# A change to a kernel

A Trainium2 kernel in Tile. Each change is traced through the code before it is run; then its result is given, and at the end why.

## The inputs

From the reference program:

~~~python
D_MODEL = 1024
BATCH = 1
SEQ = 512
DEPTH = 1
HEAD_DIM = 64
RWKV_HEADS = 6
RWKV_W = RWKV_HEADS * HEAD_DIM
D_DECAY_LORA = 64
D_AAA_LORA = 64
D_GATE_LORA = 128
RWKV_SPLITS = (RWKV_W, RWKV_W, RWKV_W, D_DECAY_LORA, D_AAA_LORA, D_GATE_LORA)
RWKV_COLS = sum(RWKV_SPLITS)
GN_EPS = 64e-5
NSA_Q_HEADS = 6
NSA_KV_GROUPS = 2
NSA_Q_PER_KV = NSA_Q_HEADS // NSA_KV_GROUPS
NSA_W = NSA_Q_HEADS * HEAD_DIM
NSA_KV_W = NSA_KV_GROUPS * HEAD_DIM
NSA_N_BRANCH = 3
NSA_SPLITS = (NSA_W,) + (NSA_KV_W,) * 6 + (NSA_Q_HEADS * NSA_N_BRANCH,)
NSA_COLS = sum(NSA_SPLITS)
CMP_LEN = 32
CMP_STRIDE = 16
CMP_HIDDEN = 128
SEL_LEN = 64
SEL_TOPK = 16
WINDOW = 512
Q_BLOCK = 64
FORCED_BONUS = 1e3
NEG_INF = -1e30
S5_GROUPS = 16
S5_CH = 16
S5_W = S5_GROUPS * S5_CH
S5_STATE = 64
DT_MIN = 0.001
DT_MAX = 0.1
D_MIX = RWKV_W + NSA_W + S5_W
N_IN = RWKV_COLS + NSA_COLS + S5_W
D_FF = 2816
CONV_W = 3
PLE_DIM = 256
NORM_EPS = 1e-6
kernel_name = "hybrid_rwkv7_nsa_s5_sandwich_block"
~~~

The reference program's inputs, by name, type and shape:

~~~text
x: float32 [1, 512, 1024]
p: float32 [1, 1, 512, 256]
pre_mix_norm: float32 [1, 1024]
post_mix_norm: float32 [1, 1024]
pre_ffn_norm: float32 [1, 1024]
post_ffn_norm: float32 [1, 1024]
w_in: float32 [1, 1024, 2834]
w_out: float32 [1, 1024, 1024]
shift_mu: float32 [1, 1408]
rw_w0: float32 [1, 384]
rw_w2: float32 [1, 64, 384]
rw_a0: float32 [1, 384]
rw_a2: float32 [1, 64, 384]
rw_g2: float32 [1, 128, 384]
rw_k_k: float32 [1, 384]
rw_k_a: float32 [1, 384]
rw_r_k: float32 [1, 384]
rw_gn_w: float32 [1, 384]
rw_gn_b: float32 [1, 384]
cmp_pe_k: float32 [1, 32, 64]
cmp_pe_v: float32 [1, 32, 64]
cmp_w1_k: float32 [1, 2048, 128]
cmp_w2_k: float32 [1, 128, 64]
cmp_w1_v: float32 [1, 2048, 128]
cmp_w2_v: float32 [1, 128, 64]
s5_lam_re: float32 [1, 16, 64]
s5_lam_im: float32 [1, 16, 64]
s5_log_dt: float32 [1, 16]
s5_b_re: float32 [1, 16, 64, 16]
s5_b_im: float32 [1, 16, 64, 16]
s5_c_re: float32 [1, 16, 16, 64]
s5_c_im: float32 [1, 16, 16, 64]
s5_d: float32 [1, 256]
s5_w_glu: float32 [1, 256, 512]
w_up: float32 [1, 1024, 5632]
conv_w: float32 [1, 3, 5632]
conv_b: float32 [1, 5632]
w_down: float32 [1, 2816, 1024]
w_ple: float32 [1, 256, 1024]
ple_norm: float32 [1, 1024]
w_ple_gate: float32 [1, 1024, 1024]
~~~

## The kernel

This version passes the check below. Parts that the changes do not touch are left out, as marked.

~~~python
import itertools
import math
from contextlib import ExitStack
import numpy as np
import concourse.bass as bass
import concourse.tile as tile
from concourse import mybir
F32 = mybir.dt.float32
F32R = mybir.dt.float32r
BF16 = mybir.dt.bfloat16
AF = mybir.ActivationFunctionType
OP = mybir.AluOpType
AX = mybir.AxisListType
T = 512
D = 1024
NT = T // 128
# ... lines 17 to 19 left out
C = 64
# ... lines 21 to 26 left out
TWO_PI = 2 * math.pi
PI_A = 6.28125
PI_B = 0.0019350051879882812
PI_C = float(np.float32(TWO_PI - PI_A - PI_B))
# ... lines 31 to 38 stand in the diff
CF = {}
_o = 0
for _n, _w in _CF:
    CF[_n] = (_o, _o + _w)
# ... lines 43 to 46 left out
for _n, _w in [("mu", 11), ("w0", 3), ("a0", 3), ("kk", 3), ("ka", 3), ("rk", 3), ("gnw", 3), ("gnb", 3), ("lre", 8), ("lim", 8), ("ldt", 8), ("pe", 32), ("conv", 44 * 4)]:
# ... lines 48 to 56 left out
def shape_constants():
# ... lines 58 to 63 left out
    r = p[:, None] % C
    t = np.arange(C)[None, :]
    lo, strict, incl = p[:, None] < C, r < t, r <= t
    put("m256", np.concatenate([incl, np.where(lo, -1.0, 1.0) * strict, np.where(lo, 1.0, -1.0) * strict, incl], 1))
# ... lines 68 to 72 left out
    for t in range(NT):
        d = (128 * t + p)[:, None] - (16 * n + 31)[None, :]
        dc.append(np.where(d >= 0, -8.0 * d, -4e33))
# ... lines 76 to 81 left out
def z_columns():
    r, k, v, wl, gl0 = 0, 384, 768, 1152, 1280
    q, kc, vc, ks, vs, kw, vw, gl, u = 1408, 1792, 1920, 2048, 2176, 2304, 2432, 2560, 2578
# ... lines 85 to 90 left out
    for h in range(3):
        m.append(np.concatenate([a(q + 64 * h, q + 64 * h + 64), a(q + 64 * (h + 3), q + 64 * (h + 3) + 64)]))
# ... lines 93 to 147 left out
class Plan:
# ... lines 149 to 151 left out
        self.hist, self.last, self.base, self.slots, self.ev = {}, {}, {}, {}, {}
# ... lines 153 to 158 left out
        live = self.slots.setdefault(key, [])
# ... lines 160 to 165 left out
    def _region(a):
# ... lines 167 to 171 left out
        lo = off % pitch if pitch else off
# ... lines 173 to 204 left out
    def op(self, e, name, f, args, kw):
# ... lines 206 to 247 left out
        for a, w in [(a, False) for a in ins] + [(a, True) for a in outs]:
            nm, p0, p1, f0, f1 = self._region(a)
            hs = self.hist.setdefault(nm, [])
# ... lines 251 to 256 left out
    def add(self, gen, prio=1, after=0.0):
        self.streams.append([gen, prio, after, "PE", None])
    def signal(self, name):
        self.ev[name] = self.end
    def run(self):
        while self.streams:
            best = None
            for s in self.streams:
                t = s[2]
                if s[4] is not None:
                    if s[4] not in self.ev:
                        continue
                    t = max(t, self.ev[s[4]])
# ... lines 270 to 272 left out
            assert best, "streams wait for each other: " + str([s[4] for s in self.streams])
# ... lines 274 to 293 left out
def body(nc, tc, ctx, A, dbg=None):
    ctx.enter_context(tc.manual_schedule())
    pl = Plan(nc)
    pe, act, dve, pool, sync = pl.PE, pl.ACT, pl.DVE, pl.POOL, pl.SP
    cst = ctx.enter_context(tc.tile_pool(name="cst", bufs=1))
    big = ctx.enter_context(tc.tile_pool(name="big", bufs=1))
    wst = ctx.enter_context(tc.tile_pool(name="wst", bufs=1))
    smp = ctx.enter_context(tc.tile_pool(name="smp", bufs=1))
    dr = ctx.enter_context(tc.tile_pool(name="dr", bufs=1, space=bass.MemoryType.DRAM))
    tp = ctx.enter_context(tc.tile_pool(name="tp", bufs=1))
    psp = ctx.enter_context(tc.tile_pool(name="psp", bufs=1, space=bass.MemoryType.PSUM))
# ... lines 305 to 307 left out
    tt, stt, ts_ = dve.tensor_tensor, dve.scalar_tensor_tensor, dve.tensor_scalar
    mul, add, sub = OP.mult, OP.add, OP.subtract
    def t2(name, shape=(128, 512), dt=F32):
        return pl.alloc("t", NMT, tp.tile(list(shape), dt, name=name, tag="t", bufs=NMT))
    def sm(name, shape, n=2):
        return pl.alloc("s_" + name, n, smp.tile(shape, F32, name=name, tag=name, bufs=n))
    def ps(tag, shape=(128, 512), name="ps"):
        return pl.alloc(tag, PB[tag], psp.tile(list(shape), F32, name=name, tag=tag, bufs=PB[tag]))
    turn = itertools.cycle("zsrrzsrr")
    def psx():
        return ps(next(turn))
    def wtile(tag, name, dt=F32, shape=(128, 1024)):
        return pl.alloc(tag, WB[tag], wst.tile(list(shape), dt, name=name, tag=tag, bufs=WB[tag]))
# ... lines 321 to 327 stand in the diff
            sync.dma_start(x_t[h], A["x"][128 * t:128 * t + 128, halves[h]])
        return x_t
    def gain_row(n):
        r = [t2("grow") for _ in range(2)]
        a, b = ROWS[n]
        for h in range(2):
            sync.dma_start(r[h], A["rows"][None, a + 512 * h:a + 512 * h + 512].to_broadcast([128, 512]))
# ... lines 335 to 340 left out
    sync.dma_start(cf, A["cf"])
    xt += [load_x(t) for t in range(1, NT)]
    sync.dma_start(cols, A["cols"])
# ... lines 344 to 350 left out
    def rsqrt(out, in_, scale, eps, w=1):
        tmp = sm("rsq_t", [128, w])
        ts_(tmp, in_, scale, eps, op0=mul, op1=add)
        pool.tensor_tensor(out, tmp, mhalf[:, :w], op=OP.pow)
    def split(src, hi, lo):
        copy(hi, src)
        tt(lo, src, hi.bitcast(F32), op=sub)
    def fetch(src, n=1024):
        wf = wtile("wf", "wf")
        sync.dma_start(wf[:, :n], src)
        return wf, n
# ... lines 362 to 366 left out
    def feed(srcs):
        it = iter(srcs)
        q, r = [], []
        def more():
            s = next(it, None)
            if s is not None:
                q.append(fetch(*s) if isinstance(s, tuple) else fetch(s))
        for _ in range(3):
            more()
        if q:
            r.append(wsplit(q.pop(0)))
        while r:
            more()
# ... lines 380 to 404 left out
    def pairT(name):
        return (big.tile([128, KT, T], F32R, name=name + "H", tag="TH", bufs=1),
                big.tile([128, KT, T], F32R, name=name + "L", tag="TL", bufs=1))
    XH, XL = pairT("X")
    def premix(t):
# ... lines 410 to 414 left out
        yield from to_T(xt[t], XH, XL, t, lambda: ps("r"))
        pl.signal(("x", t))
    Z = {}
    def then(gen, name):
        yield from gen
        pl.signal(name)
    def z_stream(names, evac):
        srcs = [A["w_z"][ZT[n]].rearrange("p k c -> p (k c)") for n in names]
        wt = A["w_tok"].rearrange("p k c -> p (k c)")
        ch = [range(0, 3), range(3, 6), range(6, 8)] if "tok" in evac else []
        for ks in ch:
            srcs.append((wt[:, TOKW * ks[0]:TOKW * (ks[-1] + 1)], TOKW * len(ks)))
        w = feed(srcs)
        for t in range(NT):
            yield ("ev", ("x", t))
        for i, n in enumerate(names):
            if i > 1:
                yield ("ev", ("z", i - 2))
# ... lines 433 to 439 left out
            pl.add(then(evac[n](n, p), ("z", i)), 0, pl.end)
        if ch:
            for i in (1, 2):
                yield ("ev", ("z", len(names) - i))
            acc = [ps("z"), ps("z"), ps("r"), ps("r")]
            for ks in ch:
                wh, wl = next(w)
                for t in range(NT):
# ... lines 448 to 452 left out
            pl.add(evac["tok"](acc), 0, pl.end)
        Z["M"] = pairT("M")
        pl.signal("z")
    S = {}
    def exp_of_tanh(out, t, tmp):
# ... lines 458 to 471 stand in the diff
        exp_of_tanh(dt, dt, den)
        for _ in range(4):
            dve.tensor_mul(dt, dt, dt)
        lr, th = f("lr"), f("th")
# ... lines 476 to 489 left out
        for a, b in ((0, 17), (17, NANG)):
# ... lines 491 to 501 left out
            sn.append(si)
            cs.append(co)
# ... lines 504 to 512 left out
        S["cos"], S["sin"] = cs[1], sn[1]
# ... lines 514 to 516 left out
        S["rho"] = rho
# ... lines 518 to 527 left out
        dve.tensor_mul(fre, fre, den)
        dve.tensor_mul(fim, pi[:, :, 1], lre)
        dve.tensor_mul(tmp, am, lim)
        dve.tensor_sub(fim, fim, tmp)
# ... lines 532 to 538 stand in the diff
        tt(u, bc(fre), raw["b_im"], op=mul)
# ... lines 540 to 546 stand in the diff
            for i in range(4):
                gg = 4 * q + i
                sh = [128, 8, 16]
                ar = pr[:, gg, 9:17][:, :, None].to_broadcast(sh)
                ai = pi[:, gg, 9:17][:, :, None].to_broadcast(sh)
                br = bbr[:, gg][:, None, :].to_broadcast(sh)
                bi = bbi[:, gg][:, None, :].to_broadcast(sh)
# ... lines 554 to 558 left out
            tt(wi, wi, wr, op=add)
            tt(wr, u, v, op=sub)
            yield
            for ri, w in ((0, wr), (1, wi)):
# ... lines 563 to 579 stand in the diff
                bi = raw["c_im"][:, gg][:, None, :].to_broadcast(sh)
                tt(u[:, i], ar, br, op=mul)
                tt(v[:, i], ai, bi, op=mul)
                tt(cr[:, i], ar, bi, op=mul)
                tt(ci[:, i], ai, br, op=mul)
# ... lines 585 to 593 stand in the diff
            pp = [ps("s"), ps("s")]
            for i in range(4):
                gg = 4 * half + i
# ... lines 597 to 605 stand in the diff
                dg = sm("dgd", [16, 4, 16])
                h0 = 8 * g2 + 4 * half
                tt(dg, ident[0:16, 0:16][:, None, :].to_broadcast([16, 4, 16]),
                   dd[:, h0:h0 + 4][:, :, None].to_broadcast([16, 4, 16]), op=mul)
# ... lines 610 to 612 left out
        for j in range(8):
            pool.dma_start(WT[16 * j:16 * j + 16, :, 16 * j:128], kd_[:, :, 0:128 - 16 * j])
        S["WT"] = WT
    def s5_u(n, p):
        m = int(n[1])
        if m == 0:
            S["ud"] = dr.tile([256, 512], F32, name="ud")
        ut = t2("ut", (128, 8, 64))
        copy(ut, p.rearrange("p (c j) -> p j c", j=8))
        yield "POOL"
# ... lines 623 to 632 stand in the diff
        yield
        E = []
        for ri in range(2):
            p = ps("s")
# ... lines 637 to 643 stand in the diff
            yield
        er, ei = E
        co, si, rho = S["cos"], S["sin"], S["rho"]
        a, b, xr, xi = (t2(n, (128, 8, 64)) for n in ("ra", "rb", "xr", "xi"))
        fl = lambda z: z.rearrange("p g c -> p (g c)")
        tt(a, er, co, op=mul)
        tt(b, ei, si, op=mul)
        tt(a, a, b, op=add)
        yield "DVE"
        dve.tensor_tensor_scan(fl(xr), fl(rho), fl(a), 0.0, op0=mul, op1=add)
        tt(a, ei, co, op=mul)
        tt(b, er, si, op=mul)
        yield "DVE"
        tt(a, a, b, op=sub)
        dve.tensor_tensor_scan(fl(xi), fl(rho), fl(a), 0.0, op0=mul, op1=add)
        yield "DVE"
        Xr, Xi = t2("Xr", (128, 8, 64)), t2("Xi", (128, 8, 64))
        l, r = slice(0, 63), slice(1, 64)
        for X_ in (Xr, Xi):
            pool.memset(X_[:, :, 0:1], 0.0)
        tt(a[:, :, l], xr[:, :, l], co[:, :, l], op=mul)
        tt(b[:, :, l], xi[:, :, l], si[:, :, l], op=mul)
        tt(Xr[:, :, r], a[:, :, l], b[:, :, l], op=sub)
        yield "DVE"
        tt(a[:, :, l], xr[:, :, l], si[:, :, l], op=mul)
        tt(b[:, :, l], xi[:, :, l], co[:, :, l], op=mul)
        tt(Xi[:, :, r], a[:, :, l], b[:, :, l], op=add)
        yield
        yd = dr.tile([16, 16, 8, 64], F32, name="yd")
        pp = [ps("s"), ps("s")]
        for gg in range(8):
            for g2 in range(2):
# ... lines 676 to 688 stand in the diff
        for k in range(2):
            sync.dma_start(wg[k], A["wglu"][k])
        yield "POOL"
        yv = yd.rearrange("g h i c -> i h g c")
        for i in range(8):
            pool.dma_start(yv[i], y[16 * i:16 * i + 16].rearrange("p a b c -> p (a b) c"))
        yt = [t2("yt") for _ in range(2)]
# ... lines 696 to 700 left out
        for m in range(2):
# ... lines 702 to 711 left out
            vs.append(th.rearrange("p (i c) -> p i c", i=8))
            yield
        S["vs"] = vs
        pl.signal("s5")
    def s5_out():
        yield ("ev", "s5")
        yield ("ev", "z")
        for m in range(2):
            oh, ol = (X_[:, 6 + m].rearrange("p (c i) -> p i c", i=8) for X_ in Z["M"])
            copy(oh, S["vs"][m], scale=0.5)
            yield "DVE"
            stt(ol, S["vs"][m], 0.5, oh.bitcast(F32), op0=mul, op1=sub)
        pl.signal("s5_out")
    R = {}
    def rw_prep():
# ... lines 727 to 733 left out
        R["om"], R["hw"] = om, hw
        R["reset"] = cst.tile([128, T], BF16, name="reset")
        pool.memset(R["reset"], 1.0)
        pool.memset(R["reset"].rearrange("p (c s) -> p c s", s=C)[:, :, 0:1], 0.0)
# ... lines 738 to 748 stand in the diff
            act.activation(o, p, AF.Identity, scale=R["om"][:, i:i + 1])
            yield "DVE"
            stt(o[:, 1:T], p[:, 0:T - 1], col("mu", i), o[:, 1:T], op0=mul, op1=add)
            if n == "wa":
                yield "ACT"
                act.activation(o[0:64], o[0:64], AF.Tanh)
            if n == "gl":
# ... lines 756 to 759 left out
            R[n] = o
            pl.signal(n)
        return evac
    def rw_elem(f):
        hw, lora = R["hw"], R["lora"]
        fs = slice(128 * f, 128 * f + 128)
        c3 = lambda z: z.rearrange("p (c s) -> p c s", s=C)
        c4 = lambda z: z.rearrange("p (t c s) -> p t c s", c=2, s=C)
        yield ("ev", "wa")
        wa = R["wa"]
        p = ps("r")
        pe.matmul(p, lora[0:64, fs], wa[0:64], start=True, stop=True)
# ... lines 772 to 774 left out
        pe.matmul(p, lora[64:128, fs], wa[64:128], start=True, stop=True)
# ... lines 776 to 779 left out
        dve.tensor_tensor_scan(cs, R["reset"], cs, 0.0, op0=mul, op1=add)
        P, IP = t2("P", (128, 8, C + 1)), t2("IP")
        pool.memset(P[:, :, 0:1], 1.0)
        act.activation(P[:, :, 1:C + 1], c3(cs), AF.Exp, scale=-0.5 * KAPPA)
        act.activation(IP, cs, AF.Exp, scale=0.5 * KAPPA)
        yield ("ev", f"k{f}")
        k = R[f"k{f}"]
        sq = t2("sq")
        act.activation(sq, k, AF.Square, scale=col("kk", f))
        dve.tensor_copy(R["PC"][:, f], P[:, :, C])
# ... lines 790 to 793 left out
        for t in range(NT):
            pe.matmul(p[:, 2 * t:2 * t + 2], sq[:, 128 * t:128 * t + 128], K("hind"), start=True, stop=True)
        rn, rt = sm("rn", [128, NT, 2]), sm("rt", [128, NT, 2])
        ts_(rt, p[:, 0:8].rearrange("p (t h) -> p t h", h=2), 1e-24, 2.0, op0=OP.max, op1=mul)
        pool.tensor_tensor(rn, rt, mhalf.rearrange("p (t h) -> p t h", h=2), op=OP.pow)
        yield "DVE"
        rb = t2("rb", (128, NT, 2, 64))
        dve.tensor_copy(rb, rn[:, :, :, None].to_broadcast([128, NT, 2, 64]))
        yield
        p = ps("r")
        for t in range(NT):
            pe.transpose(p[:, 128 * t:128 * t + 128], rb[:, t].rearrange("p h i -> p (h i)"), ident)
# ... lines 806 to 815 stand in the diff
        for q in range(2):
            w = slice(256 * q, 256 * q + 256)
            tt(bk[q][:, :, 0:4:3], c4(kk[:, w]), c4(IP[:, w]), op=mul)
            tt(bk[q][:, :, 1:3], c4(k[:, w]), c4(IP[:, w]), op=mul)
# ... lines 820 to 826 stand in the diff
            tt(g8(bh[q]), g8(bk[q]), R["PC"][:, f, 4 * q:4 * q + 4, None].to_broadcast([128, 4, 128]), op=mul)
        br = sm("br", [128, 128], 1)
        ts_(br.rearrange("p (h i) -> p h i", h=2), K("hind")[:, :, None].to_broadcast([128, 2, 64]), col("rk", f), None, op0=mul)
        tt(r, r, k, op=mul)
        yield
        AM = R["AM"]
        m = K("m256")[:, None, :].to_broadcast([128, 2, 256])
        for q in range(2):
            for hh in range(2):
                rr = slice(64 * hh, 64 * hh + 64)
                p = ps("r")
                for i in range(2):
                    for par in range(2):
# ... lines 840 to 846 stand in the diff
        for q in range(2):
            p = ps("r")
# ... lines 849 to 855 stand in the diff
        yield ("ev", f"v{f}")
        v = R[f"v{f}"]
        bv = t2("bv")
        tt(bv, p, v, op=mul)
        R["bv"].append(bv)
        p = ps("r")
        for t in range(NT):
            pe.transpose(p[:, 128 * t:128 * t + 128], v[:, 128 * t:128 * t + 128], ident)
        for par in range(2):
            i, o = slice(64 * par, 64 * par + 64), slice(64 - 64 * par, 128 - 64 * par)
            copy(R["UV"][o, par::2, :, f], p[i].rearrange("p (t h i) -> p t h i", t=4, h=2))
        yield
# ... lines 868 to 874 stand in the diff
        X = wtile("wh", "Xi", F32, sh)
# ... lines 876 to 882 stand in the diff
            yield "ACT"
        yield "DVE"
        B, tmp = wtile("wf", "B", F32, sh), wtile("wl", "tmp", F32, sh)
# ... lines 886 to 893 left out
        yield "DVE"
        T2, T3 = wtile("wh", "T2", F32, sh), wtile("wl", "T3", F32, sh)
        dve.transpose(T2.rearrange("p t u -> p (t u)"), X.rearrange("p t s -> p (t s)"))
# ... lines 897 to 926 stand in the diff
        hs = lambda hh: slice(64 * hh, 64 * hh + 64)
        def w_of(c):
            t, par = divmod(c, 2)
            b, k = slice(64 * par, 64 * par + 64), slice(64 - 64 * par, 128 - 64 * par)
            p = ps("r")
            for f in range(3):
                for hh in range(2):
                    pe.matmul(p[b, 192 * hh + 64 * f:192 * hh + 64 * f + 64],
                              AM[k, f, 4 * hh + t, 64 + 64 * par:128 + 64 * par], UV[k, c, hh, f], start=True, stop=True)
            W = t2("W", (128, 2, 192))
            copy(W[b], p[b, 0:384].rearrange("p (h i) -> p h i", h=2))
            return W
        W = w_of(0)
        Sc = None
        for t in range(NT):
            bank = None
            for par in range(2):
                c = 2 * t + par
                b = slice(64 * par, 64 * par + 64)
                al, rt = 1 + par, 3 * par
                if c < 7:
                    Wn = w_of(c + 1)
                yield
# ... lines 950 to 962 stand in the diff
                else:
                    WU = W
# ... lines 965 to 971 stand in the diff
                        ts_(u_, pu[b, 192:384], -1.0, None, op0=mul)
                    else:
                        copy(u_, pu[b, 0:192], scale=-1.0)
                yield
                if c < 7:
                    Sn = t2("S", (128, 3, 64))
# ... lines 978 to 984 stand in the diff
                        tt(Sn, p3, SD, op=add)
                    else:
                        dve.tensor_copy(Sn, p3)
                for hh in range(2):
                    for f in range(3):
                        o = bank[hh][b, 64 * f:64 * f + 64]
# ... lines 991 to 997 stand in the diff
            for hh in range(2):
                copy(o[:, :, hh], bank[hh][:, 0:192].rearrange("p (f i) -> p f i", f=3))
            pl.add(rw_out(t, o), 1, pl.end)
    def rw_out(t, o):
# ... lines 1002 to 1004 left out
        mu, var, rs = (sm(n, [128, 6]) for n in ("gmu", "gvar", "grs"))
        dve.tensor_reduce(mu, o6, axis=AX.X, op=add)
        ts_(mu, mu, -1.0 / 64, None, op0=mul)
        tt(o6, o6, b6(mu), op=add)
# ... lines 1009 to 1014 left out
        tt(o6, o6, b6(rs), op=mul)
# ... lines 1016 to 1023 left out
        for f in range(3):
            pe.matmul(p[:, 128 * f:128 * f + 128], R["g2"][:, 128 * f:128 * f + 128], R["gl"][:, w], start=True, stop=True)
        yield "DVE"
        for f in range(3):
            tt(y[:, f], y[:, f], R["bv"][f][:, w], op=add)
# ... lines 1029 to 1032 left out
        pl.signal(("rw", t))
    Q = {}
    def nsa_plain(n, p):
        o = t2(n)
        if n[0] == "q":
            for g in range(2):
                r = slice(64 * g, 64 * g + 64)
                copy(o[r], p[r], scale=1.0 / SLOPES[int(n[1]) + 3 * g])
        else:
            copy(o, p)
# ... lines 1043 to 1045 left out
    def nsa_tok(acc):
        Q["V"] = [t2("V", (128, 2, 256)) for _ in range(2)]
        g = cst.tile([128, NT, 18], F32, name="gates")
        for t in range(NT):
            copy(Q["V"][t // 2][:, t % 2], acc[t][:, 0:256])
# ... lines 1051 to 1055 left out
    def nsa_cmp():
        for s in "kv":
            w1 = []
            def more():
# ... lines 1060 to 1151 left out
    def nsa_b(b, t):
# ... lines 1153 to 1156 left out
        for h in range(H):
# ... lines 1158 to 1170 left out
            copy(eT[:, 0:nk], p[:, 0:nk])
# ... lines 1172 to 1177 left out
        copy(ob, po[:, 0:384].rearrange("p (h d) -> p h d", h=6))
        Q["o", 1 + b, t] = ob
        yield
    def nsa_s(b):
        for n in ("cmp", "q0", "q1", "q2", "ks", "kw", "tok"):
            yield ("ev", n)
        if b == 0:
            Q["dtab"] = t2("dtab")
            sync.dma_start(Q["dtab"], A["c2"])
        for t in range(NT):
            if b == 0:
                yield from nsa_c(t)
                pl.signal(("c", t))
            else:
                yield ("ev", ("c", t))
            yield from nsa_b(b, t)
# ... lines 1194 to 1196 left out
    def nsa_out(t):
        yield ("ev", (0, t))
# ... lines 1199 to 1201 left out
        cf_ = sm("coef", [128, 3, 6])
# ... lines 1203 to 1208 left out
        tt(obs[1], obs[1], obs[2], op=add)
        tt(obs[0], obs[0], obs[1], op=add)
        yield
        p = ps("s")
        of = obs[0].rearrange("p h d -> p (h d)")
# ... lines 1214 to 1216 left out
        split(p[:, 0:384].rearrange("p (j t) -> p j t", j=3), MH[:, 3:6, tw(t)], ML[:, 3:6, tw(t)])
        pl.signal(("nsa", t))
    want = lambda n: dbg in (None, n)
    names, evac = [], {}
# ... lines 1221 to 1253 stand in the diff
            evac[n] = nsa_plain
        evac["tok"] = nsa_tok
        def nsa_pre():
            yield ("ev", "q0") if not want("rw") else ("ev", "v2")
            if want("s5"):
                yield ("ev", "s5")
            yield from nsa_cmp()
# ... lines 1261 to 1263 left out
    pl.add(z_stream(names, evac), 3)
    if dbg:
        pl.run()
        M = Z["M"]
        lo, n = {"rw": (0, 3), "nsa": (3, 3), "s5": (6, 2)}[dbg]
        for m in range(n):
# ... lines 1270 to 1277 stand in the diff
    fx = ctx.enter_context(ExitStack())
    def pairH(name):
        return tuple(F["pool"].tile([128, KT, T], F32R, name=name + i, tag="H" + i, bufs=1) for i in "HL")
    def gt(name):
        return pl.alloc("g", NFF, F["pool"].tile([128, 512], F32R, name=name, tag="g", bufs=NFF))
    def tr(name):
        return t2(name, dt=F32R)
    def whole(f, get):
        out = []
        for h in range(2):
            hi, lo = get("wh_"), get("wl_")
            split(f[0][:, halves[h]], hi, lo)
            out.append((hi, lo))
        return out
    def held(f):
        hi, lo = wsplit(f)
        return [(hi[:, halves[h]], lo[:, halves[h]]) for h in range(2)]
# ... lines 1295 to 1302 left out
    def after_mix(t, parts):
        yield from add_norm(t, parts, F["gmix"])
# ... lines 1305 to 1308 left out
        for h in range(2):
            x_ = t2("xs")
            stt(x_, xt[t][h], rstd, F["gffn"][h], op0=mul, op1=mul)
            xs.append(x_)
        yield
        yield from to_T(xs, *F["HH"], t, lambda: ps("r"))
# ... lines 1315 to 1321 left out
    def glu(i, pg, pu):
        g, u = t2("cg"), t2("cu")
        yield from conv(pg, i, g)
        yield "ACT"
        act.activation(g, g, AF.Gelu_apprx_tanh)
        yield from conv(pu, NF + i, u)
        tt(u, g, u, op=mul)
# ... lines 1329 to 1331 left out
    def ple_out(t, pp):
# ... lines 1333 to 1336 left out
        for h in range(2):
            e = t2("e2")
            stt(e, pp[h], rstd, F["gple"][h], op0=mul, op1=mul)
            es.append(e)
        F["E2", t] = es
        pl.signal(("e", t))
    def after_ffn(t, parts):
        yield from add_norm(t, parts, F["gpost"])
        yield
        yield from to_T(xt[t], *F["H2"], t, lambda: ps("r"))
        pl.signal(("f", t))
    def last(t, parts):
        for h in range(2):
# ... lines 1350 to 1355 left out
            sync.dma_start(A["out"][tw(t), halves[h]], th)
        pl.signal(("l", t))
    def token_tile(acc, AT, ws, ks, t):
        for i, k in enumerate(ks):
            for h in range(2):
                mm3(acc[h], AT[0][:, k, tw(t)], AT[1][:, k, tw(t)], *ws[k][h], i == 0, i == len(ks) - 1)
            yield "free"
    def dense():
        yield ("ev", "inv")
        for t in range(NT):
            yield ("ev", ("nsa", t))
        yield ("ev", "s5_out")
        ws = {}
        for k in (6, 7):
            ws[k] = held(fetch(A["w_out"][k]))
        F["gmix"], F["gffn"], F["gple"] = (gain_row(n) for n in ("postmix", "preffn", "ple"))
        for k in (0, 1):
            ws[k] = whole(fetch(A["w_out"][k]), tr)
            yield "ACT"
        more = {k: fetch(A["w_out"][k]) for k in (2, 3, 4)}
        pt = []
        xt.clear()
        yield ("ev", "chain")
        mx.close()
        F["pool"] = fx.enter_context(tc.tile_pool(name="ff", bufs=1))
        F["HH"] = pairH("HH")
        for t in range(NT):
            yield ("ev", ("rw", t))
            xt.append(load_x(t))
            if t > 1:
# ... lines 1386 to 1392 stand in the diff
                    split(*a)
                    pt.append(a[1:])
            acc = [ps("zs"[t % 2]) for _ in range(2)]
            yield from token_tile(acc, Z["M"], ws, (6, 7, 0, 1, 2, 3, 4, 5), t)
            pl.add(after_mix(t, acc), 0, pl.end)
        wp = [held(fetch(A["w_ple"][k])) for k in range(2)]
        for t in range(NT):
            yield ("ev", ("n", t + 2) if t < 2 else ("e", t - 2))
            acc = [ps("zs"[t % 2]) for _ in range(2)]
# ... lines 1402 to 1407 left out
        ws.clear()
        w = feed([A["w_up"][m].rearrange("p k c -> p (k c)") for i in range(NF) for m in (i, NF + i)])
        for t in range(NT):
            yield ("ev", ("h", t))
            yield ("ev", ("e", t))
        Gb = pairT("G")
        for i in range(NF):
            if i > 3:
                yield ("ev", ("g", i - 4))
            if i < 8:
                G.append((Gb[0][:, i], Gb[1][:, i]))
            else:
                get = gt if i < 8 + NFF // 2 else tr
                G.append((get("GH"), get("GL")))
            pp = []
            for _ in range(2):
# ... lines 1424 to 1430 left out
                pp.append(p)
# ... lines 1432 to 1434 left out
        w = feed([A["w_down"][2 * i:2 * i + 2, :, halves[h]].rearrange("k p c -> p k c")
                  for h in range(2) for i in range(nw)])
        raw = []
# ... lines 1438 to 1442 left out
        for h in range(2):
            yield ("ev", ("g", NF - 3))
# ... lines 1445 to 1489 left out
~~~

## The check

Each version is built for the chip and then run in the instruction-level simulator with its race detector on. The run must end, and the outputs must be finite and agree with the reference within bounds. A version can fail by a data race, a semaphore race, a deadlock, NaN or inf, wrong values, a read of memory that it has not written, or a refusal by the build. The simulator fills memory that was never written with NaN and refuses most reads of bytes that still belong to an earlier tile. Tile gives a tile its slot at its first write; tiles of one tag take their slots in the order in which the code first writes them, while other ready work may be reordered; a deadlock over slots is found when the kernel is built.

## Change 1, to the kernel above

~~~diff
--- before.py
+++ after.py
@@ -31,8 +31,8 @@
 PI_LIM = 3.1415925
 NCMP = 31
 NANG = 17 + 64
-NMT = 32
-NFF = 18
+NMT = 42
+NFF = 8
 NWB = 2
 _CF = [("ident", 128), ("hind", 2), ("dctab", 128), ("nang", NANG), ("valid0", 1), ("pih", 1),
        ("m256", 256)]
@@ -321,7 +321,7 @@
     def copy(out, in_, scale=1.0):
         return act.activation(out, in_, AF.Copy, scale=scale)
     mx = ExitStack()
-    rw1 = mx.enter_context(tc.tile_pool(name="rw1", bufs=1))
+    mxp = mx.enter_context(tc.tile_pool(name="mxp", bufs=1))
     def load_x(t):
         x_t = [t2("x_t") for _ in range(2)]
         for h in range(2):
@@ -458,14 +458,14 @@
         ts_(tmp, t, -1.0, 1.0, op0=mul, op1=add)
         dve.reciprocal(tmp, tmp)
         stt(out, t, 1.0, tmp, op0=add, op1=mul)
-    def s5_params(s5p):
+    def s5_params():
         lre, lim, ldt = col("lre", 0, 8), col("lim", 0, 8), col("ldt", 0, 8)
-        f = lambda n: s5p.tile([128, 8], F32, name=n)
+        f = lambda n: sm(n, [128, 8], 1)
         raw = {}
         for n in ("b_re", "b_im", "c_re", "c_im"):
-            raw[n] = s5p.tile([128, 8, 16], F32, name=n)
+            raw[n] = t2(n, (128, 8, 16))
             sync.dma_start(raw[n], A[n])
-        dd = s5p.tile([16, 16], F32, name="dd")
+        dd = sm("dd", [16, 16], 1)
         sync.dma_start(dd, A["s5d"])
         dt, den = f("dt"), f("den")
         act.activation(dt, ldt, AF.Tanh, scale=1.0 / 32)
@@ -532,7 +532,8 @@
         dve.tensor_mul(fim, fim, den)
         yield "DVE"
         bc = lambda x: x[:, :, None].to_broadcast([128, 8, 16])
-        bbr, bbi, u, v = (s5p.tile([128, 8, 16], F32, name=n) for n in ("bbr", "bbi", "cmu", "cmv"))
+        bb = t2("bb", (128, 4, 8, 16))
+        bbr, bbi, u, v = (bb[:, i] for i in range(4))
         tt(u, bc(fre), raw["b_re"], op=mul)
         tt(v, bc(fim), raw["b_im"], op=mul)
         tt(bbr, u, v, op=sub)
@@ -540,7 +541,7 @@
         tt(v, bc(fim), raw["b_re"], op=mul)
         tt(bbi, u, v, op=add)
         yield "DVE"
-        S["WE"] = s5p.tile([128, 2, 8, 128], F32, name="WE")
+        S["WE"] = {}
         for q in range(2):
             wr, wi = t2("wer", (128, 4, 8, 16)), t2("wei", (128, 4, 8, 16))
             u, v = t2("we_u", (128, 4, 8, 16)), t2("we_v", (128, 4, 8, 16))
@@ -563,17 +564,16 @@
                 p = ps("s")
                 for i in range(4):
                     pe.transpose(p[:, 128 * i:128 * i + 128], w[:, i].rearrange("p j c -> p (j c)"), ident)
-                copy(S["WE"][:, ri, 4 * q:4 * q + 4], p.rearrange("p (i m) -> p i m", i=4))
+                S["WE"][ri, q] = we = t2("WE", (128, 4, 128))
+                copy(we, p.rearrange("p (i m) -> p i m", i=4))
                 yield
-        CR, CI = (s5p.tile([128, 8, 9, 16], F32, name=n) for n in ("CR", "CI"))
-        S["CR"], S["CI"] = CR, CI
+        S["C"] = CC = []
         f3 = lambda z: z.rearrange("p i n c -> p (i n c)")
-        for q in range(4):
+        for g0, n in ((0, 3), (3, 3), (6, 2)):
             sh = [128, 9, 16]
-            cr, ci = CR[:, 2 * q:2 * q + 2], CI[:, 2 * q:2 * q + 2]
-            u, v = t2("c_u", (128, 2, 9, 16)), t2("c_v", (128, 2, 9, 16))
-            for i in range(2):
-                gg = 2 * q + i
+            cr, ci, u, v = (t2(m, (128, n, 9, 16)) for m in ("cr", "ci", "c_u", "c_v"))
+            for i in range(n):
+                gg = g0 + i
                 ar = pr[:, gg, 0:9][:, :, None].to_broadcast(sh)
                 ai = pi[:, gg, 0:9][:, :, None].to_broadcast(sh)
                 br = raw["c_re"][:, gg][:, None, :].to_broadcast(sh)
@@ -585,9 +585,10 @@
                 yield "DVE"
             stt(f3(ci), f3(ci), -1.0, f3(cr), op0=mul, op1=sub)
             tt(f3(cr), f3(u), f3(v), op=sub)
+            CC.append((cr, ci))
             yield "DVE"
         kd_ = dr.tile([16, 16, 128], F32, name="kd_")
-        WT = s5p.tile([128, 16, 128], F32, name="WT")
+        WT = mxp.tile([128, 16, 128], F32, name="WT")
         pool.memset(WT, 0.0)
         yield
         for half in range(2):
@@ -597,9 +598,9 @@
                 for g2 in range(2):
                     r = slice(64 * g2, 64 * g2 + 64)
                     o = pp[g2][0:16, 128 * i:128 * i + 128]
-                    cw = lambda X_: X_[r, gg, 0:8].rearrange("p n c -> p (n c)")
-                    pe.matmul(o, bbr[r, gg], cw(CR), start=True, stop=False)
-                    pe.matmul(o, bbi[r, gg], cw(CI), start=False, stop=True)
+                    cw = lambda j: CC[gg // 3][j][r, gg % 3, 0:8].rearrange("p n c -> p (n c)")
+                    pe.matmul(o, bbr[r, gg], cw(0), start=True, stop=False)
+                    pe.matmul(o, bbi[r, gg], cw(1), start=False, stop=True)
             for g2 in range(2):
                 k4 = t2("k4", (16, 4, 128))
                 copy(k4, pp[g2][0:16].rearrange("p (i m) -> p i m", i=4))
@@ -623,10 +624,10 @@
         pool.dma_start(S["ud"][128 * m:128 * m + 128], ut.rearrange("p j c -> p (j c)"))
         if m == 1:
             pl.signal("u")
-    def s5_main(s5p):
-        yield from s5_params(s5p)
+    def s5_main():
+        yield from s5_params()
         yield ("ev", "u")
-        U = s5p.tile([128, 16, 64], F32, name="U", tag="U")
+        U = mxp.tile([128, 16, 64], F32, name="U", tag="U")
         uv = S["ud"].rearrange("(g h) (j c) -> j h g c", h=16, j=8)
         for j in range(8):
             pool.dma_start(U[16 * j:16 * j + 16], uv[j])
@@ -637,7 +638,7 @@
             for g in range(16):
                 gg, g2 = divmod(g, 2)
                 pe.matmul(p[64 * g2:64 * g2 + 64, 64 * gg:64 * gg + 64],
-                          S["WE"][:, ri, gg, 64 * g2:64 * g2 + 64], U[:, g], start=True, stop=True)
+                          S["WE"][ri, gg // 4][:, gg % 4, 64 * g2:64 * g2 + 64], U[:, g], start=True, stop=True)
             e = t2("E", (128, 8, 64))
             copy(e, p.rearrange("p (g c) -> p g c", g=8))
             E.append(e)
@@ -676,13 +677,13 @@
                 g = 2 * gg + g2
                 r = slice(64 * g2, 64 * g2 + 64)
                 o = pp[g2][:, 64 * gg:64 * gg + 64]
-                cw = lambda X_: X_[r, gg, 1:9].rearrange("p n c -> p (n c)")
-                pe.matmul(o, cw(S["CR"]), Xr[r, gg], start=True, stop=False)
-                pe.matmul(o, cw(S["CI"]), Xi[r, gg], start=False, stop=False)
+                cw = lambda j: S["C"][gg // 3][j][r, gg % 3, 1:9].rearrange("p n c -> p (n c)")
+                pe.matmul(o, cw(0), Xr[r, gg], start=True, stop=False)
+                pe.matmul(o, cw(1), Xi[r, gg], start=False, stop=False)
                 pe.matmul(o, S["WT"][:, 8 * g2 + gg], U[:, g], start=False, stop=True)
             if gg % 2:
                 yield
-        y = s5p.tile([128, 8, 2, 64], F32, name="y5", tag="U")
+        y = mxp.tile([128, 8, 2, 64], F32, name="y5", tag="U")
         for g2 in range(2):
             act.activation(y[:, :, g2], pp[g2].rearrange("p (g c) -> p g c", g=8), AF.Gelu_apprx_tanh)
         wg = [t2("wglu") for _ in range(2)]
@@ -738,11 +739,11 @@
         R["lora"], R["g2"] = t2("lora", (128, 384)), t2("g2", (128, 384))
         sync.dma_start(R["lora"], A["lora"])
         sync.dma_start(R["g2"], A["g2"])
-        R["AR"] = rw1.tile([128, 3, NT, 4, C], F32, name="AR")
-        R["BK"] = rw1.tile([128, 3, 8, 128], F32, name="BK")
-        R["UV"] = rw1.tile([128, 8, 2, 3, 64], F32, name="UV")
+        R["AR"], R["BK"], R["XT"] = {}, {}, {}
+        R["UV"] = mxp.tile([128, 8, 2, 3, 64], F32, name="UV")
+        R["AM"] = mxp.tile([128, 3, 8, 256], F32, name="AM")
         R["bv"] = []
-        R["PC"] = rw1.tile([128, 3, 8], F32, name="PC")
+        R["PC"] = sm("PC", [128, 3, 8], 1)
     def rw_z(i):
         def evac(n, p):
             o = t2(n)
@@ -806,10 +807,12 @@
         kk = t2("kk")
         stt(kk, k, col("kk", f), p, op0=mul, op1=mul)
         tt(k, k, fac, op=mul)
-        AR = R["AR"][:, f]
+        for q in range(2):
+            R["AR"][f, q] = t2("AR", (128, 2, 4, C))
         P4 = P.rearrange("p (t c) s -> p t c s", c=2)
         yield "DVE"
-        tt(AR[:, :, 1:3], c4(kk), P4[:, :, :, 0:C], op=mul)
+        for q in range(2):
+            tt(R["AR"][f, q][:, :, 1:3], c4(kk)[:, 2 * q:2 * q + 2], P4[:, 2 * q:2 * q + 2, :, 0:C], op=mul)
         stt(kk, a, 1.0, kk, op0=add, op1=mul)
         yield "DVE"
         bk = [t2("bk", (128, 2, 4, C)) for _ in range(2)]
@@ -820,7 +823,8 @@
             yield "DVE"
         yield ("ev", f"r{f}")
         r = R[f"r{f}"]
-        tt(AR[:, :, 0:4:3], c4(r), P4[:, :, :, 1:C + 1], op=mul)
+        for q in range(2):
+            tt(R["AR"][f, q][:, :, 0:4:3], c4(r)[:, 2 * q:2 * q + 2], P4[:, 2 * q:2 * q + 2, :, 1:C + 1], op=mul)
         bh = [t2("bh", (128, 2, 4, C)) for _ in range(2)]
         for q in range(2):
             g8 = lambda z: z.rearrange("p t (c e) s -> p (t c) (e s)", c=2)
@@ -840,7 +844,7 @@
                         e = slice(2 * par, 2 * par + 2)
                         pe.matmul(p[:, 256 * i + 128 * par:256 * i + 128 * par + 128],
                                   bk[q][rr, i, e].rearrange("p e s -> p (e s)"),
-                                  AR[rr, 2 * q + i, e].rearrange("p e s -> p (e s)"), start=True, stop=True)
+                                  R["AR"][f, q][rr, i, e].rearrange("p e s -> p (e s)"), start=True, stop=True)
                 u = 4 * hh + 2 * q
                 tt(AM[:, f, u:u + 2], p.rearrange("p (i c) -> p i c", i=2), m, op=mul)
                 yield "free"
@@ -849,7 +853,8 @@
             for c in range(4):
                 pe.transpose(p[:, 128 * c:128 * c + 128],
                              bh[q][:, c // 2, 2 * (c % 2):2 * (c % 2) + 2].rearrange("p e s -> p (e s)"), ident)
-            copy(R["BK"][:, f, 4 * q:4 * q + 4], p.rearrange("p (c j) -> p c j", c=4))
+            R["BK"][f, q] = t2("BK", (128, 4, 128))
+            copy(R["BK"][f, q], p.rearrange("p (c j) -> p c j", c=4))
             yield "free"
         p = ps("r")
         pe.matmul(p, br, r, start=True, stop=True)
@@ -868,7 +873,8 @@
     q32 = [slice(32 * q, 32 * q + 32) for q in range(4)]
     c0 = [64, 96, 128, 160]
     def rw_inverse():
-        AM, XT = R["AM"], R["XT"]
+        AM, XT = R["AM"], [t2("XT", (128, 8, 64)) for _ in range(3)]
+        R["XT"] = XT
         sh = (128, 32, 32)
         AT = wtile("wf", "AT", F32, sh)
         pool.memset(AT[:, :, 24:32], 0.0)
@@ -876,7 +882,8 @@
         pool.memset(X, 1.0)
         pool.affine_select(X, X, pattern=[[1, 32], [-1, 32]], compare_op=OP.is_equal, fill=0.0, base=0,
                            channel_multiplier=0)
-        pool.memset(XT, 0.0)
+        for f in range(3):
+            pool.memset(XT[f], 0.0)
         for f in range(3):
             for q in range(4):
                 copy(AT[q32[q], :, 8 * f:8 * f + 8], AM[q32[q], f, :, c0[q]:c0[q] + 32].rearrange("p u t -> p t u"))
@@ -897,30 +904,31 @@
         dve.transpose(T3, X.rearrange("p t s -> p s t"))
         yield "ACT"
         for q in range(4):
-            copy(XT[q32[q], :, 32 * (q % 2):32 * (q % 2) + 32], T2[q32[q], :, 0:24].rearrange("p t u -> p u t"))
+            for f in range(3):
+                copy(XT[f][q32[q], :, 32 * (q % 2):32 * (q % 2) + 32],
+                     T2[q32[q], :, 8 * f:8 * f + 8].rearrange("p t u -> p u t"))
             yield "ACT"
-        for g in range(2):
+        for f in range(3):
             p = ps("r")
-            for i in range(12):
-                f, u = divmod(12 * g + i, 8)
+            for u in range(8):
                 for par in range(2):
                     lo, hi = q32[2 * par], q32[2 * par + 1]
                     cc = c0[2 * par + 1]
-                    pe.matmul(p[hi, 32 * i:32 * i + 32], AM[lo, f, u, cc:cc + 32], T3[lo, :, 12 * g + i],
+                    pe.matmul(p[hi, 32 * u:32 * u + 32], AM[lo, f, u, cc:cc + 32], T3[lo, :, 8 * f + u],
                               start=True, stop=True)
-            Y = t2("Y", (128, 12, 32))
+            Y = t2("Y", (128, 8, 32))
             for par in range(2):
                 hi = q32[2 * par + 1]
-                copy(Y[hi], p[hi, 0:384].rearrange("p (u s) -> p u s", u=12))
+                copy(Y[hi], p[hi, 0:256].rearrange("p (u s) -> p u s", u=8))
             yield
             p = ps("r")
-            for i in range(12):
+            for u in range(8):
                 for par in range(2):
                     lo, hi = q32[2 * par], q32[2 * par + 1]
-                    pe.matmul(p[lo, 32 * i:32 * i + 32], Y[hi, i], T2[hi, :, 12 * g + i], start=True, stop=True)
+                    pe.matmul(p[lo, 32 * u:32 * u + 32], Y[hi, u], T2[hi, :, 8 * f + u], start=True, stop=True)
             for par in range(2):
                 lo = q32[2 * par]
-                copy(XT[lo, 12 * g:12 * g + 12, 32:64], p[lo, 0:384].rearrange("p (u t) -> p u t", u=12))
+                copy(XT[f][lo, :, 32:64], p[lo, 0:256].rearrange("p (u t) -> p u t", u=8))
             yield
     def rw_chain():
         AM, UV, AR, XT, BK, PC = (R[n] for n in ("AM", "UV", "AR", "XT", "BK", "PC"))
@@ -950,13 +958,13 @@
                 if bank is None:
                     bank = [ps("r"), ps("r")]
                 if c:
-                    SD = t2("SD", (128, 3, 64))
                     if c < 7:
+                        SD = t2("SD", (128, 3, 64))
                         pool.tensor_tensor(SD, Sc, PC[:, :, c:c + 1].to_broadcast([128, 3, 64]), op=mul)
                     WU = t2("WU", (128, 2, 192))
                     for hh in range(2):
                         for f in range(3):
-                            pe.matmul(bank[hh][b, 192 + 64 * f:256 + 64 * f], AR[hs(hh), f, t, al], Sc[hs(hh), f],
+                            pe.matmul(bank[hh][b, 192 + 64 * f:256 + 64 * f], AR[f, t // 2][hs(hh), t % 2, al], Sc[hs(hh), f],
                                       start=True, stop=True)
                         tt(WU[b, hh], bank[hh][b, 192:384], W[b, hh], op=add)
                     yield
@@ -965,7 +973,7 @@
                 pu = ps("r")
                 for hh in range(2):
                     for f in range(3):
-                        pe.matmul(pu[b, 192 * hh + 64 * f:192 * hh + 64 * f + 64], XT[b, 8 * f + 4 * hh + t],
+                        pe.matmul(pu[b, 192 * hh + 64 * f:192 * hh + 64 * f + 64], XT[f][b, 4 * hh + t],
                                   WU[b, hh, 64 * f:64 * f + 64], start=True, stop=True)
                     u_ = UV[b, c, hh].rearrange("p f i -> p (f i)")
                     if hh:
@@ -978,7 +986,7 @@
                     p2 = ps("r")
                     for hh in range(2):
                         for f in range(3):
-                            pe.matmul(p2[hs(hh), 64 * f:64 * f + 64], BK[:, f, c, hs(hh)], UV[:, c, hh, f],
+                            pe.matmul(p2[hs(hh), 64 * f:64 * f + 64], BK[f, c // 4][:, c % 4, hs(hh)], UV[:, c, hh, f],
                                       start=True, stop=True)
                     p3 = p2[:, 0:192].rearrange("p (f i) -> p f i", f=3)
                     if c:
@@ -991,7 +999,7 @@
                         pe.matmul(o, AM[:, f, 4 * hh + t, 192 * par:192 * par + 64], UV[:, c, hh, f],
                                   start=True, stop=(c == 0))
                         if c:
-                            pe.matmul(o, AR[hs(hh), f, t, rt], Sc[hs(hh), f], start=False, stop=True)
+                            pe.matmul(o, AR[f, t // 2][hs(hh), t % 2, rt], Sc[hs(hh), f], start=False, stop=True)
                 if c < 7:
                     Sc, W = Sn, Wn
             o = t2("o", (128, 3, 2, 64))
@@ -1221,33 +1229,26 @@
     for t in range(NT):
         pl.add(premix(t), 0)
     rw_prep()
-    if want("s5"):
-        sx = ExitStack()
-        s5p = sx.enter_context(tc.tile_pool(name="s5p", bufs=1))
-        names += ["u0", "u1"]
-        evac.update(u0=s5_u, u1=s5_u)
-        pl.add(s5_main(s5p), 1)
-        pl.add(s5_out(), 1)
     if want("rw"):
         for i, n in enumerate(["wa", "gl"] + [c + str(f) for c in "krv" for f in range(3)]):
             evac[n] = rw_z(i)
-        names += ["wa", "gl"] + [c + str(f) for f in range(3) for c in "krv"]
+        names += ["wa"] + [c + str(f) for f in range(3) for c in "krv"]
         def rw_all():
             for f in range(3):
-                if f == 0 and want("s5"):
-                    yield ("ev", "s5")
-                    sx.close()
-                if f == 0:
-                    rw2 = mx.enter_context(tc.tile_pool(name="rw2", bufs=1))
-                    R["AM"] = rw2.tile([128, 3, 8, 256], F32, name="AM")
-                    R["XT"] = rw2.tile([128, 24, 64], F32, name="XT")
                 yield from rw_elem(f)
             yield ("ev", "z")
             yield from rw_inverse()
             pl.signal("inv")
             yield from rw_chain()
             pl.signal("chain")
-        pl.add(rw_all(), 1)
+        pl.add(rw_all(), 0)
+    if want("s5"):
+        names += ["u0", "u1"]
+        evac.update(u0=s5_u, u1=s5_u)
+        pl.add(s5_main(), 1)
+        pl.add(s5_out(), 1)
+    if want("rw"):
+        names += ["gl"]
     if want("nsa"):
         names += ["kc", "vc", "q0", "q1", "q2", "ks", "kw"]
         for n in names[-7:]:
@@ -1270,8 +1271,6 @@
             o = t2("dbgo")
             tt(o, M[0][:, lo + m].bitcast(F32), M[1][:, lo + m].bitcast(F32), op=add)
             sync.dma_start(A["o"][128 * m:128 * m + 128], o)
-        if dbg == "s5":
-            sx.close()
         mx.close()
         return
     F = {}
@@ -1386,7 +1385,7 @@
                 yield ("ev", ("n", t - 2))
             if t == 0:
                 for k in range(2, 6):
-                    ws[k] = whole(more.get(k) or fetch(A["w_out"][k]), gt)
+                    ws[k] = whole(more.get(k) or fetch(A["w_out"][k]), gt if k < 2 + NFF // 4 else tr)
                 for k in range(2):
                     a = (t2("ptf"), tr("pth"), tr("ptl"))
                     sync.dma_start(a[0], A["pT"][k])
~~~

### Trace

1. The diff, in order.
 - NMT 32 to 42, NFF 18 to 8: slots of tags "t" and "g".
 - Pool rw1 becomes mxp.
 - s5_params: small tiles go to smp with one buffer each, raw to "t".
 - bbr, bbi, u, v become views of one tile `bb`.
 - WE becomes four "t" tiles, CR/CI three pairs, WT goes to mxp.
 - The kernel-building matmuls, U, E, the y matmuls and y5 get new operands.
 - R: AR, BK, XT become dicts at first; UV and AM are in mxp; PC is in smp.
 - rw_elem: AR and BK are written per (f, q).
 - rw_inverse: XT becomes three tiles, and the loop 2x12 becomes 3x8.
 - rw_chain: SD moves under c < 7, with new AR, XT, BK indices.
 - Setup: s5p, sx and rw2 go; rw_all gets priority 0; gl is named later.
 - dense: ws[4], ws[5] go to "t".

2. Shapes in "t". AR (2,4,64), BK (4,128), XT (8,64), WE (4,128) and bb (4,8,16) each hold 512 floats. cr holds 3·9·16 = 432. The existing P, (8,65), holds 520 floats or 2080 bytes. No new tile enlarges the slot.

3. Space. The old mix phase had rw1 = 3·12288 + 96 = 36960, plus s5p: raw 2048, bb set 2048, WE 8192, CR/CI 9216, WT 8192, U 4096 = 33792, and small tiles. That is 70752 before the small tiles. The new one has mxp = WT 8192 + UV 12288 + AM 24576 + U 4096 = 49152, and ten more "t" slots, 20800: 69952. Later, HH and HL take 32768 and "g" takes 8·2048 = 16384, also 49152, against 69632 before. With the slots, 69952 is 320 above the old later phase but below the old mix phase. Small tiles now persist in smp. The absolute total cannot be formed because the other pools are omitted; the growth against the old peak is not positive.

4. AR. First trip f=0, q=0: `c4(kk)[:, 0:2]` is [128,2,2,64], `P4[:, 0:2, :, 0:C]` the same, and the target `[:, :, 1:3]` the same. At q=1 token tiles 2 and 3 go to AR[f,1]. The r write fills planes 0 and 3 before `tt(r, r, k, op=mul)` changes r. In the chain, t=0 reads AR[f,0] at 0, t=2 reads AR[f,1] at 0, and t=3 reads AR[f,1] at 1. With par=0, al=1 and rt=0; with par=1, al=2 and rt=3. All four planes have a writer, so this closes.

5. BK. Elem block q, c=0..3 goes to BK[f,q][:, c]. The chain reads `BK[f, c // 4][:, c % 4, hs(hh)]`: c=0 gives (0,0), c=3 (0,3), c=4 (1,0), c=6 (1,2). This matches.

6. XT. Old index 8f + 4hh + t becomes XT[f] at 4hh + t, with a maximum of 7. Diagonal blocks come from T2 columns 8f..8f+7. The cross term at f=2, u=7 reads T3 column 23, below the 24 live ones. p holds 8·32 = 256 columns and the copies take 0:256. Y rows hi are written and only Y[hi] is read. The remaining block is zeroed by `pool.memset(XT[f], 0.0)`. Each matmul is a single start/stop, so a later first_mm in the bank harms no open group. It closes.

7. Is R["XT"] bound when read? rw_inverse binds it and rw_all runs the chain afterwards. AM is bound in rw_prep, before any rw_elem runs. PC is written by `dve.tensor_copy(R["PC"][:, f], P[:, :, C])` for each f.

8. S5 pieces. Groups (0,3),(3,3),(6,2): gg=0 is CC[0] at 0, gg=4 is CC[1] at 1, gg=7 is CC[2] at 1, inside n=2. The stt and tt pair runs over exactly 432 or 288 written floats. WE at gg=5 is tile (ri,1) at 1, which holds group 5. bbr as `bb[:, 0]` takes `[r, gg]` and gives [64,16], as before. Both matmul operands remain in SBUF on the same 64 rows.

9. SD at c=7: is it read? `tt(Sn, p3, SD)` stands under c < 7, so no.

10. Pool lifetime. mx.close() now also frees WT, U and y5. dense waits for "s5_out" and "chain" before it; s5_out waits for "s5", signalled after y5 was sent. AM's last reads precede "chain". AM no longer reuses s5p, so removing the wait for s5 before rw_elem exposes no shared bytes.

11. Event order. gl follows u1; its reader rw_out is added in the chain, after ("ev","z"). u0 and u1 follow nine k/r/v tiles and need only the z stream. nsa_pre waits for v2 and s5. No event loop appears.

12. FFN counts. gt serves i = 8..11, four pairs = 8 slots. tr serves 12..21, twenty "t" tiles against ten before: +10, equal to NMT's growth. ws[2], ws[3] use 8 "g" slots; ws[4], ws[5] put 8 into "t". That is below +10.

13. "t" pressure in the mix. Chain start: AR 6, BK 6, XT 3, bv 3, g2, gl = 20, plus kc, vc, q, ks, kw and two V = 9, plus about 8 for S, W, WU, o: 37 of 42. If s5 were still alive with cos, sin, rho and six C tiles it would exceed 42. The chain waits for "z", which comes eight names and tok after u, so s5 has time to finish; nothing printed orders it.

14. rw_elem f=2 beside s5: finished AR/BK 8, bv 2, lora, g2, wa, three inputs and about eight temporaries give 24; s5 holds about 17, so about 41. This is within one or two of the limit. The interleaving depends on Plan lines left out, and a shortage would be a slot deadlock at build. Small-tile tag collisions in smp also rest on omitted lines.

15. Weighing. Every index, writer and shape closes, and space does not grow at the peak. The one open fault is slot exhaustion in "t" while rw_elem and s5 overlap, possible but not shown. The riskiest new access is the long-lived AR/BK tiles in the rotating tag, whose fit rests on the ten added slots. The forecast leans to a pass, with deadlock next.

Verdict before the run: it passes the check (chance of passing: 62 in 100).

### Result

The version deadlocked.

~~~text
DeadlockException: Deadlock detected!
Tile V_1737 (needed by I-1743, InstActivation from kernel.py::206) is waiting for a slot of tag 't' of pool 'tp' (bufs=42); all of that tag's slots are held by AR_1050, AR_1051, AR_511, AR_512, AR_801, AR_802, BK_1164, BK_1171, BK_607, BK_614, BK_891, BK_898, V_1736, XT_1713, XT_1714, XT_1715, Xi_1705, Xr_1704, bv_1181, bv_619, bv_903, ci_1241, ci_1292, ci_1350, co_358, cr_1240, cr_1291, cr_1349, g2_119, gl_1108, kc_1199, ks_1494, kw_1535, q0_1313, q1_1361, q2_1430, ra_1659, rb_1660, si_357, vc_1264, xi_1662, xr_1661.
If the tiles on a line above must be live at the same time, raise bufs= for their tag or give some of them another tag.
  line 1485, in kernel: with tile.TileContext(nc) as tc, ExitStack() as ctx:
~~~

## Trying a fix

Step 13 found it: at `V_1737`, s5 holds 14 slots (six `cr`/`ci`), RWKV 20 with three `XT`, NSA 8: 42. Repair: order `rw_inverse` after s5; for step 13's remaining squeeze, start `nsa_pre` after the chain, whose tiles leave little room for NSA temporaries.

~~~diff
--- before.py
+++ after.py
@@ -1238,4 +1238,6 @@
                 yield from rw_elem(f)
             yield ("ev", "z")
+            if want("s5"):
+                yield ("ev", "s5")
             yield from rw_inverse()
             pl.signal("inv")
@@ -1256,5 +1258,5 @@
         evac["tok"] = nsa_tok
         def nsa_pre():
-            yield ("ev", "q0") if not want("rw") else ("ev", "v2")
+            yield ("ev", "q0") if not want("rw") else ("ev", "chain")
             if want("s5"):
                 yield ("ev", "s5")
~~~

Without the three `XT` tiles both `V` tiles fit with 40 slots held, and s5 can then drop its 14. The chain starts with 29 long-lived tiles and leaves 13 slots for `S`, `SD`, `W`, `WU` and `o`. The events run u, s5, inv, chain, cmp, with no loop. No space is added. What remains is the left-out part of `rw_out`, the NSA code, and the later `t` load in `dense`, which this fault hid. Chance of passing: 66 in 100.

The patched version passed the check.

The run confirms that the patched version builds and passes the check; it was not run on a chip. The patch cures the shortage but adds more order than the message asks for: the wait in `rw_inverse`'s caller meets the message, while starting `nsa_pre` at "chain" gives up the overlap of `nsa_cmp` with the inverse and chain. That second edit guesses at left-out NSA lines, and neither edit was tested alone. The try's 13 free slots do not count the two tiles behind `S["vs"]`, which may still wait for `s5_out`; whether they use "t" stands in left-out lines. Waiting for "s5" before the token matmuls is another place, which was not tried.

## Why change 1 failed

The rule, from the message, is that a tile waits until its tag has a free slot, and a build in which that slot cannot come free is refused. Before the change, `yield ("ev", "s5")` stood before `rw_elem`, so S5's work tiles were finished before AR, BK, bv and XT were filled (g2 and gl did not wait for it), and AR, BK, XT and the C tiles lay outside "t". The change took away both protections, while NMT rose by ten. The message lists the holders; the lines of `Plan` that fixed the order of their last uses are left out.

On a chip. The build stops while the instructions are being ordered, so no program exists and nothing reaches a chip.

The trace in hindsight. Step 13 had the arithmetic but not the conclusion. It closed with "so s5 has time to finish; nothing printed orders it", assuming completion from the distance between names. It also chose chain start, although `pl.signal("z")` comes right after the tok evacuation is added, so `rw_inverse` may allocate XT before V while S5 is still at work.

Its 20 plus 9 long-lived tiles make 29; co, si and six C tiles make 37. The six from `("ra", "rb", "xr", "xi")` and `Xr, Xi = t2(...)` give 43, which needs no rho.

Step 10 tested the removed S5 wait only for shared bytes, not for how many slots then live together. Step 14 examined an earlier overlap than the one that failed, and step 15 wrongly took that overlap for the one open fault.

To carry over. When a change moves long-lived tiles into a shared rotating tag or removes an event wait between streams, add up the live tiles of all the streams that use the tag at each point where no event separates them, including every tile of a multi-tile allocation, and compare the sum with `bufs`. A larger sum is a deadlock only where no holder can be released before the waiting write.
